# A change to a kernel

A Trainium2 kernel in raw Bass. Each change is traced through the code before it is run; then its result is given, and at the end why.

## The inputs

From the reference program:

~~~python
D_MODEL = 1024
BATCH = 1
SEQ = 256
DEPTH = 1
CTX_LEN = 256
GRID_W = 64
D_MIX = D_MODEL
ATTN_WIDTH = D_MIX // 2
SSM_WIDTH = D_MIX - ATTN_WIDTH
HEAD_DIM = 64
N_Q_HEADS = ATTN_WIDTH // HEAD_DIM
N_KV_HEADS = N_Q_HEADS // 4
KV_WIDTH = N_KV_HEADS * HEAD_DIM
Q_BLOCK = 128
ATTN_SCALE = HEAD_DIM ** -0.5
ROPE_THETA = 10000.0
ROPE_HALF = HEAD_DIM // 2
ROPE_FREQS = ROPE_HALF // 2
SSM_GROUP = 16
N_SSM_GROUPS = SSM_WIDTH // SSM_GROUP
SSM_STATE = 64
N_DIRS = 2
NORM_EPS = 1e-6
Q_END = ATTN_WIDTH
K_END = Q_END + KV_WIDTH
V_END = K_END + KV_WIDTH
GA_END = V_END + ATTN_WIDTH
U_END = GA_END + SSM_WIDTH
IN_WIDTH = U_END + SSM_WIDTH
kernel_name = 'hymba_gqa_s5_diffusion_layer'
~~~

The reference program's inputs, by name, type and shape:

~~~text
x: float32 [1, 256, 1024]
c: float32 [1, 1024]
ctx: float32 [1, 256, 1024]
c_ctx: float32 [1024]
w_ada: float32 [1, 1024, 3072]
b_ada: float32 [1, 3072]
pre_norm: float32 [1, 1024]
post_norm: float32 [1, 1024]
w_in: float32 [1, 1024, 2304]
q_norm: float32 [1, 64]
k_norm: float32 [1, 64]
ssm_lam_re: float32 [1, 2, 32, 64]
ssm_lam_im: float32 [1, 2, 32, 64]
ssm_log_dt: float32 [1, 2, 32]
ssm_b_re: float32 [1, 2, 32, 64, 16]
ssm_b_im: float32 [1, 2, 32, 64, 16]
ssm_c_re: float32 [1, 2, 32, 16, 64]
ssm_c_im: float32 [1, 2, 32, 16, 64]
ssm_d: float32 [1, 32, 16]
w_glu: float32 [1, 512, 512]
b_glu: float32 [1, 512]
w_out: float32 [1, 1024, 1024]
~~~

## The kernel

This version passes the check below. Parts that the changes do not touch are left out, as marked.

~~~python
from contextlib import ExitStack
import concourse.bass as bass
from concourse import mybir
ALU = mybir.AluOpType
ACT = mybir.ActivationFunctionType
F32 = mybir.dt.float32
F32R = mybir.dt.float32r
AX_X = mybir.AxisListType.X
P = 128
D = 1024
KT = D // P
S_LAT = 256
S_CTX = 256
TOK = S_CTX + S_LAT
HD = 64
NH = 8
NKV = 2
KEYT = TOK // P
EPS = 1e-6
G = 32
SP_ = 16
L = 8
NC = S_LAT // L
TAPS = L + 1
SEG = 4
NJ = NC // SEG
ROW = 2 * SEG * 2 * G
GW = G * SP_
SSM_N = 64
Q0, KV0, GA0, U0, GS0 = 0, 512, 768, 1280, 1792
BW = 256
BLK = KT * BW
SLOTS = 5
ADA = (0, 4, 1, 5, 2, 6, 3, 7)
STREAM = ([("ada", 0), ("ada", 4), ("u", 0), ("u", 1)] + [("ada", b) for b in ADA[2:]]
# ... lines 36 to 39 left out
SLOT = dict(zip(STREAM, (0, 1, 2, 3, 4, 0, 1, 4, 0, 1, 4, 0, 1, 2, 3, 4, 0, 1, 2, 3, 4, 0, 1, 2, 3, 4, 0, 1)))
BEFORE = {}
# ... lines 42 to 45 left out
def last_reader(key):
    kind, b = key
    if kind == "ada":
        return ("ada", ADA.index(b)) if b < 8 else ("gate", b - 8)
    return {"u": ("u", 3), "kv": ("kv", 3), "q": ("q", b), "ga": ("ga", 2 * b + 1),
            "gs": ("gs", 2 * b + 1), "T": ("y", 1), "glu": ("glu", 3)}[kind]
SPLIT = (("q", 0), ("q", 1), ("ga", 0), ("ga", 1), ("gs", 0), ("gs", 1))
USES = {}
RESULTS = {}
def _results():
    USES.clear()
    RESULTS.clear()
    def put(key, bank):
        USES[bank] = USES.get(bank, 0) + 1
        RESULTS[key] = (bank, USES[bank])
# ... lines 61 to 80 left out
    for n in range(2):
        put(("q", n), 5 + n)
    for n in range(4):
        put(("ga", n), (0, 1, 4, 7)[n])
    for n in range(4):
        put(("gs", n), (0, 1, 4, 7)[n])
    put(("kT", 0), 3)
    put(("qT", 0), 2)
    put(("qT", 1), 7)
    for n in range(2 * NH):
        put(("sc", n), 4 + n % 3)
        put(("pt", n), 2 + n % 2)
    for n in range(NH // 2):
        put(("o", n), 7)
    for kind, count in (("gate", 4), ("gb", 2), ("y", 2), ("yT", 2)):
        for n in range(count):
            put((kind, n), n % 2)
    for n in range(4):
        put(("glu", n), (0, 1, 6, 7)[n])
    for n in range(4):
        put(("out", n), (4, 5, 2, 3)[n])
_results()
BESIDE = [[("gate", 0), ("gate", 1)],
          [("gate", 2), ("gate", 3)], [], [], [], [], [("gb", 0)], [("gb", 1)], [("y", 0)], [], [("y", 1)]]
TWO_PI = 6.283185307179586
PI32 = 3.1415925
INV_2PI = 1.0 / TWO_PI
ROUND = 12582912.0
# ... lines 109 to 111 left out
MISC = 2
FIRST = {"cc": 2 * KT, "bias": 2 * KT, "pre": KT, "lam": 3 * G}
TABLES = {"quad": P, "id16": SP_, "d": 8, "bglu": 4, "rope": 4 * HD}
def bcast(ap, at, n):
    dims = [list(d) for d in ap.ap]
    dims.insert(at, [0, n])
    return bass.AP(ap.tensor, ap.offset, dims)
def columns(ap, widths):
    views, at = {}, 0
    for name, width in widths.items():
        views[name] = ap[:, at:at + width]
        at += width
    return views
def hymba_layer(nc, x, first_in, ctx_in, w_ada, b_ada_g, post, w_in, qk_norm, bc_in, w_glu, w_out,
                ident_in, tables_in, out):
    kernel_scratch = nc.dram_tensor("toeplitz_rows", [G, SP_, (2 * L - 1) * SP_], F32, kind="Internal")
    rows = kernel_scratch.ap()
    with ExitStack() as stack:
        def sb(name, *shape):
            return stack.enter_context(nc.sbuf_tensor(name, [P, *shape], F32))
        def sem(name):
            return stack.enter_context(nc.semaphore(name))
        def overlay(first, *rest):
            with nc.sbuf_tensor(first[0], [P, first[1]], first[2]) as under:
                pass
            return [under] + [stack.enter_context(nc.sbuf_tensor(name, [P, width], kind)) for name, width, kind in rest]
        ps = stack.enter_context(nc.psum_tensor("ps", [P, 8, 512], F32))
# ... lines 139 to 141 left out
        psi = sb("psi", 2, G, TAPS, SP_)
# ... lines 143 to 145 left out
        U = sb("U", G, 2 * NC)
# ... lines 147 to 149 left out
        V = sb("V", KEYT, NKV * HD)
        bc_mem = sb("bc_mem", 4, GW)
        bh = sb("bh", 2, GW + SP_)
# ... lines 153 to 160 left out
        ssq = sb("ssq", 40)
        rstd = sb("rstd", 40)
# ... lines 163 to 174 left out
        quad, id16, dcol, bglu, ropes = columns(tables, TABLES).values()
# ... lines 176 to 178 left out
        S = scan_mem[:, :].rearrange("p (j b s r g) -> p j b s r g", j=NJ, b=2, s=SEG, r=2)
# ... lines 180 to 196 left out
        merged = phi_mem[:, 0:2048].rearrange("p (k t) -> p k t", k=KT)
        hprev = phi_mem[:, 2048:4096].rearrange("p (c r g) -> p c r g", c=NC, r=2)
        PT = phi_mem[:, 4096:8192].rearrange("p (b h k t) -> p b h k t", b=2, h=2, k=KEYT)
        pool_t = pool_mem[:, 0:1024].rearrange("p (i n) -> p i n", i=2)
        m_rows = pool_mem[:, :].rearrange("p (g n) -> p g n", g=8)
        gate_m = bc_mem[:, 0:2, :].rearrange("p a b -> p (a b)")
        rot_b = gate_m[:, 0:640]
        post_b = bc_mem[:, 2:4, :].rearrange("p a b -> p (a b)")
        y_sb = hT_mem[:, 0:1024].rearrange("p (t g q) -> p t g q", g=8, t=L)
        yT = hT_mem[:, 1024:2048].rearrange("p (j t c) -> p j t c", j=4, t=L)
        gpost = hT_mem[:, 2048:3072]
        sig = hT_mem[:, 3072:4096].rearrange("p (i t c) -> p i t c", i=4, t=L)
        e_phi = kT[:, :].rearrange("p (t r g) -> p t r g", t=L, r=2)
# ... lines 210 to 216 left out
        skip = sb("skip", 8, SP_)
# ... lines 218 to 221 left out
        bank_drained = [sem(f"bank_drained{b}") for b in range(8)]
# ... lines 223 to 226 left out
        misc_loaded = sem("misc_loaded")
# ... lines 228 to 249 left out
        pool_consts = sem("pool_consts")
        psi_ready = sem("psi_ready")
        bblk_ready = sem("bblk_ready")
        skip_ready = sem("skip_ready")
        rows_written = sem("rows_written")
        ssqk_ready = sem("ssqk_ready")
        rstdqk_ready = sem("rstdqk_ready")
        w8_ready = sem("w8_ready")
        scan_step = sem("scan_step")
        carry_step = sem("carry_step")
        hprev_ready = sem("hprev_ready")
        qT_zeroed = sem("qT_zeroed")
        rot_ready = sem("rot_ready")
# ... lines 263 to 274 left out
        def filled(eng, key):
            bank, use = RESULTS[key]
            eng.wait_ge(bank_filled[bank], use)
            return bank
        def drained(eng, key):
            bank, use = RESULTS[key]
            eng.wait_ge(bank_drained[bank], use)
        def block_of(key):
            return ring[:, SLOT[key], :]
        def loaded(eng, key):
            eng.wait_ge(slot_loaded[SLOT[key]], LOADS[key])
        LOADS = {}
# ... lines 287 to 292 left out
        def _(sp):
            def cols(w, c0):
                return w.rearrange("(k p) n -> p k n", p=P)[:, :, c0:c0 + BW]
# ... lines 296 to 302 left out
            for key in STREAM:
# ... lines 304 to 313 left out
                if kind in sources:
                    w, c0 = sources[kind]
                    sp.dma_start(dst.rearrange("p (k n) -> p k n", k=KT), cols(w, c0 + b * BW)).then_inc(done, 16)
                elif kind == "glu":
                    sp.dma_start(dst.rearrange("p (k n) -> p k n", k=4),
# ... lines 319 to 339 left out
        def _(pool):
            steps = [0]
            def step(ins):
                steps[0] += 1
                ins.then_inc(pool_step, 1)
                return steps[0]
            pool.memset(silu_c[:, :, :], 0.0).then_inc(silu_zeroed, 1)
            pool.memset(mhalf[:, :], -0.5).then_inc(pool_consts, 1)
            pool.memset(bh[:, :, GW:GW + SP_], 0.0).then_inc(pool_consts, 1)
            pool.memset(pw[:, 0, 0, :], 1.0).then_inc(pool_consts, 1)
            pool.memset(pw[:, 0, 1, :], 0.0).then_inc(pool_consts, 1)
            pool.memset(qT[:, :, :], 0.0).then_inc(qT_zeroed, 1)
            def rsqrt(n0, n1, ready, count):
                s = step(pool.tensor_scalar(rstd[:, n0:n1], ssq[:, n0:n1], 1.0 / count, EPS, ALU.mult, ALU.add))
                pool.wait_ge(pool_step, s)
                pool.tensor_tensor(rstd[:, n0:n1], rstd[:, n0:n1], mhalf[:, 0:n1 - n0], ALU.pow).then_inc(ready, 1)
            pool.wait_ge(pool_consts, 4)
            for half in range(2):
# ... lines 358 to 364 left out
            def cmat(ap, g0):
                return bcast(ap[:, g0 * SP_:(g0 + 4) * SP_].rearrange("p (g q) -> p g q", g=4), 2, L)
            def power(r, g0):
                return bcast(e_psi[:, :, r, g0:g0 + 4].rearrange("p t g -> p g t"), 3, SP_)
            def spread_b():
                filled(pool, ("xT", KT - 1))
                s = step(pool.memset(b_blk[:, :, :, :], 0.0))
                pool.wait_ge(pool_step, s)
                for r in range(2):
                    for d in range(2):
                        pool.tensor_copy(b_blk[d * 64:(d + 1) * 64, r, :, d * SP_:(d + 1) * SP_],
                                         bh[d * 64:(d + 1) * 64, r, 0:GW].rearrange("p (g q) -> p g q", g=G))\
                            .then_inc(bblk_ready, 1)
                        pool.wait_ge(bblk_ready, 2 * r + d + 1)
# ... lines 379 to 394 left out
            pool.wait_ge(pool_step, steps[0])
            pool.tensor_copy(psi[:, 1, :, 0, :], neg_c[:, 1, :].rearrange("p (g q) -> p g q", g=G)).then_inc(psi_ready, 1)
            pool.wait_ge(psi_ready, 1)
            pool.dma_start(post_b, bass.AP(post.tensor, post.offset, [[0, P], [1, D]])).then_inc(post_loaded, 16)
            pool.wait_ge(misc_loaded, 16 * MISC)
            pool.tensor_tensor(skip[:, :, :], bcast(dcol[:, :], 2, SP_), bcast(id16[:, :], 1, 8), ALU.mult)\
                .then_inc(skip_ready, 1)
            pool.wait_ge(h_high_ready, 1)
            pool.tensor_tensor(h_low, hT[:, :, S_CTX:TOK], h_high.bitcast(F32), ALU.subtract).then_inc(h_low_ready, 1)
            for n, key in enumerate(SPLIT):
                if n == 4:
                    pool.wait_ge(ssqk_ready, 3)
                    rsqrt(4, 28, rstdqk_ready, HD)
                pool.wait_ge(w_high_ready, n + 1)
                pool.tensor_tensor(ring_low[SLOT[key]][:, :], block_of(key), w_high[n % 3].bitcast(F32), ALU.subtract)\
                    .then_inc(w_low_ready, 1)
            pool.wait_ge(hprev_ready, 8)
            pool.dma_start(brow, bass.AP(b_ada_g.tensor, b_ada_g.offset, [[0, P], [1, D]])).then_inc(brow_loaded, 16)
            for t in range(2):
# ... lines 414 to 416 left out
        def _(act):
            def load(dst, src, s):
                act.dma_start(dst, src).then_inc(s, 16)
# ... lines 420 to 429 left out
            for i in range(4):
                act.wait_ge(xc_loaded[i], 16)
                if i:
                    act.wait_ge(ssx_ready, i)
                act.activation(phi_mem[:, 0:1024], xc[:, i, :], ACT.Square, accum_out=ssq[:, i:i + 1]).then_inc(ssx_ready, 1)
            def copy_xT(k):
                bank = filled(act, ("xT", k))
                act.activation(hT[:, k, :], ps[:, bank, :], ACT.Copy).then_inc(bank_drained[bank], 1)
            def copy_ada(b):
                bank = filled(act, ("ada", b))
                if b >= 2:
                    filled(act, ("mT", b - 2))
                act.activation(m_ada[:, b % 2, :], ps[:, bank, 0:BW], ACT.Copy).then_inc(bank_drained[bank], 1)
            def copy_phi(n):
                for h in range(2):
                    bank = filled(act, ("phi", n, h))
                    act.activation(phi[:, 4 * n + 2 * h:4 * n + 2 * h + 2, :, :].rearrange("p g r n -> p (g r n)"),
                                   ps[:, bank, :], ACT.Copy).then_inc(bank_drained[bank], 1)
            act.wait_ge(ssx_ready, 4)
            copy_ada(0)
# ... lines 450 to 458 left out
            for t in range(4):
                bank = filled(act, ("u", t))
                act.activation(u_sb[:, :, t, :], ps[:, bank, :].rearrange("p (g q) -> p g q", g=G), ACT.Copy)\
                    .then_inc(bank_drained[bank], 1)
            copy_phi(3)
            for n in range(8):
                bank = filled(act, ("UT", n))
                v = ps[0:64, bank, :].rearrange("p (g c t) -> p t g c", g=4, t=2)
                act.activation(U[0:64, 4 * n:4 * n + 4, :], v[:, 0], ACT.Copy)
                act.activation(U[64:128, 4 * n:4 * n + 4, :], v[:, 1], ACT.Copy).then_inc(bank_drained[bank], 1)
            copy_phi(4)
            def copy_lags():
                for h in range(2):
                    bank = filled(act, ("M", h))
                    act.activation(m_rows[:, 4 * h:4 * h + 4, SP_:TAPS * SP_],
                                   ps[:, bank, :].rearrange("p (g n) -> p g n", g=4), ACT.Copy).then_inc(bank_drained[bank], 1)
            def copy_sums():
                act.wait_ge(w8_ready, 1)
                for n in range(8):
                    bank = filled(act, ("S", n))
                    r, g0 = n // 4, (n % 4) * 8
                    act.activation(S[:, :, :, :, r, g0:g0 + 8].rearrange("p j b s g -> p g (b s) j"),
                                   ps[:, bank, :].rearrange("p (g s j) -> p g s j", g=8, j=NJ), ACT.Copy)\
                        .then_inc(bank_drained[bank], 1)
            chain = [0]
            def act_chain(ins):
                chain[0] += 1
                ins.then_inc(act_step, 1)
                act.wait_ge(act_step, chain[0])
            def split(n):
                loaded(act, SPLIT[n])
                for key in ((("S", 6), ("S", 7)), (("kv", 3),), (("kv", 3),), (("q", 1),), (("q", 1),), (("ga", 1),))[n]:
                    filled(act, key)
                if n in (1, 2):
                    act.wait_ge(h_low_ready, 1)
                act.activation(w_high[n % 3], block_of(SPLIT[n]), ACT.Copy).then_inc(w_high_ready, 1)
            for n in range(4):
                if n == 3:
# ... lines 497 to 499 left out
                    filled(act, ("S", 7))
                    act.activation(h_high, hT[:, :, S_CTX:TOK], ACT.Copy).then_inc(h_high_ready, 1)
                    split(0)
                    copy_lags()
                bank = filled(act, ("kv", n))
                dst = kc_raw[:, n, :] if n < 2 else raw[:, n - 2, 512:640]
                act_chain(act.activation(dst, ps[:, bank, 0:P], ACT.Copy))
                act.activation(V[:, n, :], ps[:, bank, P:2 * P], ACT.Copy).then_inc(bank_drained[bank], 1)
                if n < 3:
                    copy_phi(5 + n)
            split(1)
            for n in range(4):
                for h in range(NKV):
# ... lines 513 to 515 left out
                    if (n, h) == (3, 1):
                        ins.then_inc(ssqk_ready, 1)
                    else:
                        act_chain(ins)
            split(2)
            for t in range(2):
                bank = filled(act, ("q", t))
                act.activation(raw[:, t, 0:512], ps[:, bank, :], ACT.Copy).then_inc(bank_drained[bank], 1)
            split(3)
            split(4)
            for gate, kind in ((ga, "ga"), (gs, "gs")):
                for n in range(4):
                    bank = filled(act, (kind, n))
                    act.activation(gate[:, n, :], ps[:, bank, 0:S_LAT], ACT.Silu).then_inc(bank_drained[bank], 1)
                    if kind == "ga" and n == 1:
                        split(5)
            bank = filled(act, ("kT", 0))
            act.activation(kT[:, :], ps[:, bank, :], ACT.Copy).then_inc(bank_drained[bank], 1)
            act.wait_ge(qT_zeroed, 1)
            for t in range(2):
                bank = filled(act, ("qT", t))
                for half in range(2):
                    rows_ = slice(64 * half, 64 * half + 64)
# ... lines 539 to 542 left out
                    else:
                        ins.then_inc(bank_drained[bank], 1)
            def copy_pt(n):
                bank = filled(act, ("pt", n))
                h, t = n // 2, n % 2
                if h >= 4:
                    act.wait_ge(bank_filled[7], RESULTS[("o", h // 2 - 2)][1])
                act.activation(PT[:, (h // 2) % 2, h % 2, :, t * P:(t + 1) * P],
                               ps[:, bank, :].rearrange("p (k t) -> p k t", k=KEYT), ACT.Copy).then_inc(bank_drained[bank], 1)
            def copy_gates(s):
                for kind, n in BESIDE[s]:
                    if kind == "gate":
                        bank = filled(act, ("gate", n))
                        if n == 0:
                            act.wait_ge(rot_ready, 6)
                        act.activation(gate_m[:, n * BW:(n + 1) * BW], ps[:, bank, 0:BW], ACT.Copy)\
                            .then_inc(bank_drained[bank], 1)
            copy_gates(0)
            for s in range(NH + 1):
                if s < NH:
                    for t in range(2):
                        n = 2 * s + t
                        bank = filled(act, ("sc", n))
                        act.wait_ge(max_ready, n + 1)
# ... lines 567 to 570 left out
                        act.activation(prob[:, n % 4, :], ps[:, bank, :], ACT.Exp, bias=nmax[:, n:n + 1],
                                       accum_out=rsum[:, n:n + 1]).then_inc(bank_drained[bank], 1)
                copy_gates(s + 1)
                if s >= 1:
                    copy_pt(2 * s - 2)
                    copy_pt(2 * s - 1)
            for h in range(2):
                bank = filled(act, ("y", h))
                act.activation(y_sb[:, :, 4 * h:4 * h + 4, :].rearrange("p t g q -> p g t q"), ps[:, bank, :].rearrange("p (g t q) -> p g t q", g=4, t=L),
                               ACT.Gelu_apprx_tanh).then_inc(bank_drained[bank], 1)
            for n in range(4):
                bank = filled(act, ("glu", n))
                act.activation(sig[:, n], ps[:, bank, 0:S_LAT].rearrange("p (t c) -> p t c", t=L), ACT.Sigmoid,
                               bias=bglu[:, n:n + 1]).then_inc(sig_ready, 1)
            for n in range(4):
                bank = filled(act, ("out", n))
                if n:
                    act.wait_ge(sso_ready, n)
                act.activation(sq_out[:, :], ps[:, bank, :], ACT.Square, accum_out=ssq[:, 28 + n:29 + n]).then_inc(sso_ready, 1)
        @block.vector
        def _(dve):
            steps = [0]
            def step(ins):
                steps[0] += 1
                ins.then_inc(dve_step, 1)
                return steps[0]
            def settle(s=None):
                dve.wait_ge(dve_step, steps[0] if s is None else s)
            tt = dve.tensor_tensor
            ts = dve.tensor_scalar
# ... lines 601 to 662 left out
            def double(tab, n):
                m = min(n, tab.shape[1] - 1 - n)
                t4 = [vt[:, i, 0:m * G].rearrange("p (e g) -> p e g", g=G) for i in range(4)]
                cmul(tab[:, n + 1:n + 1 + m, 0, :], tab[:, n + 1:n + 1 + m, 1, :], tab[:, 1:1 + m, 0, :], tab[:, 1:1 + m, 1, :],
                     bcast(tab[:, n, 0, :], 1, m), bcast(tab[:, n, 1, :], 1, m), t4)
                settle()
# ... lines 669 to 675 left out
            def gq(ap):
                return ap.rearrange("p (g q) -> p g q", g=G)
# ... lines 678 to 697 left out
            def ada_reduce(n):
                b = ADA[n]
                bank = filled(dve, ("mT", n))
                dve.tensor_reduce(red[:, b, :, :], ps[:, bank, 0:2 * P].rearrange("p (f j v) -> p f v j", f=2, j=4)[:, :, 0:2, :],
                                  AX_X, ALU.add).then_inc(bank_drained[bank], 1)
# ... lines 703 to 717 left out
            def discretise_b():
                tmp = [vt[:, i, :].rearrange("p (g q) -> p g q", g=G) for i in range(4)]
                dve.wait_ge(bc_loaded, 16)
                cmul(gq(bh[:, 0, 0:GW]), gq(bh[:, 1, 0:GW]), bcast(sm(20), 2, SP_), bcast(sm(21), 2, SP_),
                     gq(bc_mem[:, 0, :]), gq(bc_mem[:, 1, :]), tmp, last=bh_ready)
                dve.wait_ge(bh_ready, 1)
# ... lines 724 to 735 left out
            def as_matrix(m, re, im):
                step(dve.tensor_copy(m[:, 0, :], re))
                step(dve.tensor_copy(m[:, 2, :], im))
                step(ts(m[:, 1, :], im, -1.0, None, ALU.mult))
                settle()
# ... lines 741 to 751 left out
            def chunk(mat, b, prev, here, out_, signal, done):
                p_, q_ = prod[:, 0:4 * b, :], qsum[:, 0:2 * b, :]
                matv = bcast(mat[:, :, :].rearrange("p (o k) g -> p o (k g)", o=2), 1, b)
                pk = p_.rearrange("p (b k) g -> p k b g", k=2)
                tt(p_.rearrange("p (b o k) g -> p b o (k g)", b=b, o=2), matv,
                   bcast(prev.rearrange("p (b n) -> p b n", b=b), 2, 2), ALU.mult).then_inc(signal, 1)
                dve.wait_ge(signal, done + 1)
                tt(q_, pk[:, 0], pk[:, 1], ALU.add).then_inc(signal, 1)
                dve.wait_ge(signal, done + 2)
                tt(out_, here, q_.rearrange("p b g -> p (b g)"), ALU.add).then_inc(signal, 1)
            chunk(a4, nb, scan_mem[:, 0:ROW], scan_mem[:, ROW:2 * ROW], scan_mem[:, ROW:2 * ROW], scan_step, 0)
            with dve.Fori(1, NJ - 1) as j:
# ... lines 764 to 769 left out
            for m in range(2 * SEG - 2):
                b, sg = (m + 1) // SEG, (m + 1) % SEG
                if m:
                    dve.wait_ge(carry_step, 3 * m)
                chunk(a64, 1, before, flat(S[:, NJ - 1, b, sg]), flat(carry[:, m]), carry_step, 3 * m)
                before = flat(carry[:, m])
            dve.wait_ge(carry_step, 3 * (2 * SEG - 2))
            fixed = [0]
            def fix_up(part):
                r, stage = part // 3, part % 3
                hr, hi = (bcast(carry[:, SEG - 2:, x_, :], 1, NJ) for x_ in range(2))
                wr, wi = (bcast(w8[:, 0:NJ, x_, :], 2, SEG) for x_ in range(2))
                t1, t2 = S[:, :, 0, :, 0, :], S[:, :, 0, :, 1, :]
                hp = hprev.rearrange("p (s j) r g -> p j s r g", s=SEG)
                if stage == 0:
                    a, b = ((hr, hi), (hi, hr))[r]
                    if r == 1:
                        dve.wait_ge(hprev_ready, 4)
                    step(tt(t1, wr, a, ALU.mult))
                    fixed[0] = step(tt(t2, wi, b, ALU.mult))
                elif stage == 1:
                    settle(fixed[0])
                    fixed[0] = step(tt(t1, t1, t2, ALU.subtract if r == 0 else ALU.add))
                if stage:
                    d, j_first, j_rest, order = ((0, 0, slice(1, NJ), slice(None)),
                                                 (1, NJ - 1, slice(NJ - 2, None, -1), slice(None, None, -1)))[stage - 1]
                    settle(fixed[0])
                    h = slice(64 * d, 64 * d + 64)
                    dve.tensor_copy(hp[h, j_first, order, r, :], t1[h, 0]).then_inc(hprev_ready, 1)
                    tt(hp[h, j_rest, order, r, :], t1[h, 1:NJ], S[h, 0:NJ - 1, 1, :, r, :], ALU.add).then_inc(hprev_ready, 1)
            for t in range(2):
                drained(dve, ("q", t))
                sq = rot_a if t == 0 else rot_b
                step(tt(sq[:, 0:512], raw[:, t, 0:512], raw[:, t, 0:512], ALU.mult))
                settle()
                dve.tensor_reduce(ssq[:, 4 + 10 * t:12 + 10 * t], sq[:, 0:512].rearrange("p (h d) -> p h d", h=8), AX_X, ALU.add)\
                    .then_inc(ssqk_ready, 1)
            for part in range(6):
                fix_up(part)
            bank = filled(dve, ("M0", 0))
            dve.wait_ge(skip_ready, 1)
            tt(m_rows[:, :, 0:SP_], ps[:, bank, 0:8 * SP_].rearrange("p (g n) -> p g n", g=8), skip[:, :, :], ALU.add)\
                .then_inc(bank_drained[bank], 1)
            dve.wait_ge(misc_loaded, 16 * MISC)
            step(ts(gains[:, 0, :], gains[:, 0, :], float(HD) ** -0.5, None, ALU.mult))
            settle()
            dve.wait_ge(ssqk_ready, 3)
            dve.wait_ge(rstdqk_ready, 1)
            for t in range(2):
                k3 = kc_raw[:, t, :].rearrange("p (h d) -> p h d", h=NKV)
                step(tt(k3, k3, bcast(rstd[:, 24 + 2 * t:26 + 2 * t], 2, HD), ALU.mult))
                settle()
                tt(k3, k3, bcast(gains[:, 1, :], 1, NKV), ALU.mult).then_inc(rot_ready, 1)
            for t in range(2):
                h3 = raw[:, t, :].rearrange("p (h d) -> p h d", h=10)
# ... lines 825 to 837 left out
                settle()
                tt(raw[:, t, 0:512].rearrange("p (i half d) -> p half i d", half=2, d=HD),
                   rot_a[:, 0:512].rearrange("p (half i d) -> p half i d", half=2, d=HD),
                   rot_b[:, 0:512].rearrange("p (half i d) -> p half i d", half=2, d=HD), ALU.add).then_inc(rot_ready, 1)
                tt(raw[:, t, 512:640], rot_a[:, 512:640], rot_b[:, 512:640], ALU.add).then_inc(rot_ready, 1)
                dve.wait_ge(rot_ready, 4 + 2 * t)
            def norm(n):
                bank, use = RESULTS[("sc", n)]
                dve.wait_ge(bank_drained[bank], use)
                step(dve.reciprocal(rinv[:, n:n + 1], rsum[:, n:n + 1]))
                settle()
                ts(prob[:, n % 4, :], prob[:, n % 4, :], rinv[:, n:n + 1], None, ALU.mult).then_inc(prob_ready, 1)
            def merge_attn(i):
                bank = filled(dve, ("o", i))
                if i == 0:
                    for n in range(4):
                        drained(dve, ("ga", n))
                tt(merged[:, i, :], ps[:, bank, 0:S_LAT], ga[:, i, :], ALU.mult).then_inc(bank_drained[bank], 1)
            for s in range(NH + 2):
                if s < NH:
                    for t in range(2):
                        n = 2 * s + t
                        bank = filled(dve, ("sc", n))
                        dve.tensor_reduce(nmax[:, n:n + 1], ps[:, bank, :], AX_X, ALU.max, negate=True).then_inc(max_ready, 1)
                    norm(2 * s)
                    norm(2 * s + 1)
                for kind, h in BESIDE[s + 1]:
                    if kind == "gb":
# ... lines 866 to 868 left out
                        c = slice(512 * h, 512 * h + 512)
                        tt(gpost[:, c], ps[:, bank, :], brow[:, c], ALU.add).then_inc(bank_drained[bank], 1)
                        drained(dve, ("gb", h))
                        tt(gpost[:, c], gpost[:, c], post_b[:, c], ALU.mult).then_inc(gpost_ready, 1)
                if s >= 3 and s % 2 == 1:
                    merge_attn((s - 3) // 2)
            for h in range(2):
                bank = filled(dve, ("yT", h))
                dve.tensor_copy(yT[:, :, 4 * h:4 * h + 4, :].rearrange("p j t c -> p t j c"),
                                ps[:, bank, :].rearrange("p (t j c) -> p t j c", t=4, j=4)).then_inc(bank_drained[bank], 1)
            for n in range(4):
                drained(dve, ("gs", n))
# ... lines 881 to 906 left out
        def _(pe):
            mm = pe.matmul
            def free(key):
                bank, use = RESULTS[key]
                if use > 1:
                    pe.wait_ge(bank_drained[bank], use - 1)
                return bank
            def fill(ins, bank):
                ins.then_inc(bank_filled[bank], 1)
            def ada(n, key, b):
                bank = free(key)
                loaded(pe, ("ada", b))
                w = block_of(("ada", b)).rearrange("p (k n) -> p k n", k=KT)
                for k in range(KT):
                    j = k % 4
                    last = mm(ps[32 * j:32 * j + 32, bank, 0:BW], silu_c[:, k, :], w[:, k, :], start=k < 4, stop=k >= 4)
                fill(last, bank)
            def turn_ada(n):
                bank = free(("mT", n))
                drained(pe, ("ada", n))
                for f in range(2):
                    last = pe.transpose(ps[:, bank, f * P:(f + 1) * P], m_ada[:, n % 2, f * P:(f + 1) * P], ident[:, :])
                fill(last, bank)
            def turn_x(k):
                bank = free(("xT", k))
                for i in range(4):
                    if k == 0:
                        pe.wait_ge(xn_ready, i + 1)
                    last = pe.transpose(ps[:, bank, i * P:(i + 1) * P], xc[:, i, k * P:(k + 1) * P], ident[:, :])
                fill(last, bank)
            pe.wait_ge(ident_loaded, 16)
            pe.wait_ge(silu_ready, 1)
            def turn_phi(n):
                pe.wait_ge(phiT_ready, 2 * n + 2)
                for h in range(2):
                    bank = free(("phi", n, h))
                    for i in range(4):
                        g, r = 2 * h + i // 2, i % 2
                        last = pe.transpose(ps[:, bank, i * P:(i + 1) * P],
                                            phiT[:, n % 2, g, r].rearrange("p t q -> p (t q)"), ident[:, :])
                    fill(last, bank)
            def project_u(pair, b):
                if b == 0:
                    pe.wait_ge(h_ready, 4 * pair + 4)
                loaded(pe, ("u", b))
                w = block_of(("u", b)).rearrange("p (k n) -> p k n", k=KT)
                for t in range(4):
                    bank = free(("u", t)) if pair == 0 and b == 0 else RESULTS[("u", t)][0]
                    for k in (2 * pair, 2 * pair + 1):
                        last = mm(ps[:, bank, b * BW:(b + 1) * BW], hT[:, k, t::4], w[:, k, :],
                                  start=k == 0 and b == 0, stop=k == KT - 1 and b == 1)
                    if pair == 3 and b == 1:
                        fill(last, bank)
            def ada_block(n):
                ada(n, ("ada", n), ADA[n])
# ... lines 962 to 1002 left out
            def project(key, wkey, c0, off=0, done=True):
                bank, use = RESULTS[key]
                if off == 0:
                    free(key)
                loaded(pe, wkey)
                w = block_of(wkey).rearrange("p (k n) -> p k n", k=KT)
                for k in range(KT):
                    last = mm(ps[:, bank, off:off + BW], hT[:, k, c0:c0 + P], w[:, k, :], start=k == 0, stop=k == KT - 1)
                if done:
                    fill(last, bank)
# ... lines 1013 to 1049 left out
            def parts(wkey):
                n = SPLIT.index(wkey)
                high = w_high[n % 3].rearrange("p (k n) -> p k n", k=KT)
                low = ring_low[SLOT[wkey]][:, :].rearrange("p (k n) -> p k n", k=KT)
                return n, ((h_high, high), (h_low, high), (h_high, low))
            def wait_part(n, part):
                pe.wait_ge((w_high_ready, h_low_ready, w_low_ready)[part], (n + 1, 1, n + 1)[part])
            for b in range(2):
                n, products = parts(("q", b))
                for t in range(2):
                    bank = free(("q", t)) if b == 0 else RESULTS[("q", t)][0]
                    for part, (h, w) in enumerate(products):
                        if t == 0:
                            wait_part(n, part)
                        for k in range(KT):
                            last = mm(ps[:, bank, b * BW:(b + 1) * BW], h[:, k, t * P:(t + 1) * P], w[:, k, :],
# ... lines 1066 to 1068 left out
            for kind in ("ga", "gs"):
                for i in range(4):
# ... lines 1071 to 1073 left out
                    for part, (h, w) in enumerate(products):
                        if i % 2 == 0:
                            wait_part(n, part)
                        for k in range(KT):
                            last = mm(ps[:, bank, 0:S_LAT], w[:, k, c0:c0 + P], h[:, k, :],
                                      start=part == 0 and k == 0, stop=part == 2 and k == KT - 1)
                    fill(last, bank)
            bank = free(("kT", 0))
            pe.wait_ge(rot_ready, 2)
            for n in range(4):
                if n == 2:
                    pe.wait_ge(rot_ready, 6)
                src = kc_raw[:, n, :] if n < 2 else raw[:, n - 2, 512:640]
                last = pe.transpose(ps[:, bank, n * P:(n + 1) * P], src, ident[:, :])
# ... lines 1088 to 1093 left out
            def scores(n):
                h, t = n // 2, n % 2
                bank = free(("sc", n))
                if n == 0:
                    drained(pe, ("kT", 0))
                    drained(pe, ("qT", 0))
                    drained(pe, ("qT", 1))
                fill(mm(ps[:, bank, :], qT[:, h, t * P:(t + 1) * P], kT[:, :], start=True, stop=True), bank)
            def turn_probs(n):
                bank = free(("pt", n))
                pe.wait_ge(prob_ready, n + 1)
                for k in range(KEYT):
                    last = pe.transpose(ps[:, bank, k * P:(k + 1) * P], prob[:, n % 4, k * P:(k + 1) * P], ident[:, :])
                fill(last, bank)
            def attend(i):
                bank = free(("o", i))
                for n in range(4 * i, 4 * i + 4):
                    drained(pe, ("pt", n))
                kv = i // 2
                for k in range(KEYT):
                    for e in range(2):
                        last = mm(ps[64 * e:64 * e + 64, bank, 0:S_LAT], V[:, k, kv * HD:(kv + 1) * HD], PT[:, i % 2, e, k, :],
                                  start=k == 0, stop=k == KEYT - 1)
                fill(last, bank)
            def gate_rows(h):
                bank = free(("gb", h))
                if h == 0:
                    for n in range(4):
                        drained(pe, ("gate", n))
                    pe.wait_ge(misc_loaded, 16 * MISC)
                c = slice(512 * h, 512 * h + 512)
                fill(mm(ps[:, bank, :], quad[:, :], gate_m[:, c], start=True, stop=True), bank)
            def ssm_out(h):
                bank = free(("y", h))
                if h == 0:
                    pe.wait_ge(hprev_ready, 8)
                    loaded(pe, ("T", 0))
                    loaded(pe, ("T", 1))
                for i in range(4):
                    for part in range(3):
                        for j in range(4):
                            g = 8 * j + 4 * h + i
                            if part < 2:
                                a, b = hprev[:, :, part, g], psi[:, part, g, 1:TAPS, :]
                            else:
                                T = block_of(("T", g // 16)).rearrange("p (g n) -> p g n", g=16)
                                a, b = U[:, g, NC:2 * NC], T[:, g % 16, :]
                            last = mm(ps[32 * j:32 * j + 32, bank, i * P:(i + 1) * P], a, b, start=part == 0, stop=part == 2)
                fill(last, bank)
            def beside(s):
                for kind, n in BESIDE[s]:
                    if kind == "gate":
                        ada(n, ("gate", n), 8 + n)
                    elif kind == "gb":
                        gate_rows(n)
                    else:
                        ssm_out(n)
            beside(0)
            for s in range(NH + 2):
                if s < NH:
                    scores(2 * s)
                    scores(2 * s + 1)
                beside(s + 1)
                if 1 <= s <= NH:
# ... lines 1158 to 1203 left out
def kernel(x, c, ctx, c_ctx, w_ada, b_ada, pre_norm, post_norm, w_in, q_norm, k_norm,
# ... lines 1205 to 1213 left out
    def states(a):
        a = np.asarray(a)[0]
        return np.moveaxis(a, 2, 1).reshape(P, -1)
# ... lines 1217 to 1225 left out
    quad = np.zeros((P, P), f)
# ... lines 1227 to 1246 left out
    for name, a in arrays.items():
        arrays[name] = np.ascontiguousarray(a)
        args[name] = nc.dram_tensor(name, arrays[name].shape, F32, kind="ExternalInput").ap()
    args["out"] = nc.dram_tensor("out", (S_LAT, D), F32, kind="ExternalOutput").ap()
# ... lines 1251 to 1254 left out
~~~

## The check

Each version is built for the chip and then run in the instruction-level simulator with its race detector on. The run must end, and the outputs must be finite and agree with the reference within bounds. A version can fail by a data race, a semaphore race, a deadlock, NaN or inf, wrong values, a read of memory that it has not written, or a refusal by the build. The simulator fills memory that was never written with NaN and refuses most reads of bytes that still belong to an earlier tile.

## Change 1, to the kernel above

~~~diff
--- before.py
+++ after.py
@@ -84,6 +84,8 @@
         put(("ga", n), (0, 1, 4, 7)[n])
     for n in range(4):
         put(("gs", n), (0, 1, 4, 7)[n])
+    for n in range(4):
+        put(("gate", n), n % 2)
     put(("kT", 0), 3)
     put(("qT", 0), 2)
     put(("qT", 1), 7)
@@ -92,7 +94,7 @@
         put(("pt", n), 2 + n % 2)
     for n in range(NH // 2):
         put(("o", n), 7)
-    for kind, count in (("gate", 4), ("gb", 2), ("y", 2), ("yT", 2)):
+    for kind, count in (("gb", 2), ("y", 2), ("yT", 2)):
         for n in range(count):
             put((kind, n), n % 2)
     for n in range(4):
@@ -200,7 +202,7 @@
         pool_t = pool_mem[:, 0:1024].rearrange("p (i n) -> p i n", i=2)
         m_rows = pool_mem[:, :].rearrange("p (g n) -> p g n", g=8)
         gate_m = bc_mem[:, 0:2, :].rearrange("p a b -> p (a b)")
-        rot_b = gate_m[:, 0:640]
+        rot_b = bh[:, :, :].rearrange("p r n -> p (r n)")[:, 0:640]
         post_b = bc_mem[:, 2:4, :].rearrange("p a b -> p (a b)")
         y_sb = hT_mem[:, 0:1024].rearrange("p (t g q) -> p t g q", g=8, t=L)
         yT = hT_mem[:, 1024:2048].rearrange("p (j t c) -> p j t c", j=4, t=L)
@@ -253,7 +255,8 @@
         skip_ready = sem("skip_ready")
         rows_written = sem("rows_written")
         ssqk_ready = sem("ssqk_ready")
-        rstdqk_ready = sem("rstdqk_ready")
+        meansq_ready = sem("meansq_ready")
+        rms_ready = sem("rms_ready")
         w8_ready = sem("w8_ready")
         scan_step = sem("scan_step")
         carry_step = sem("carry_step")
@@ -402,9 +405,6 @@
             pool.wait_ge(h_high_ready, 1)
             pool.tensor_tensor(h_low, hT[:, :, S_CTX:TOK], h_high.bitcast(F32), ALU.subtract).then_inc(h_low_ready, 1)
             for n, key in enumerate(SPLIT):
-                if n == 4:
-                    pool.wait_ge(ssqk_ready, 3)
-                    rsqrt(4, 28, rstdqk_ready, HD)
                 pool.wait_ge(w_high_ready, n + 1)
                 pool.tensor_tensor(ring_low[SLOT[key]][:, :], block_of(key), w_high[n % 3].bitcast(F32), ALU.subtract)\
                     .then_inc(w_low_ready, 1)
@@ -529,6 +529,17 @@
                     act.activation(gate[:, n, :], ps[:, bank, 0:S_LAT], ACT.Silu).then_inc(bank_drained[bank], 1)
                     if kind == "ga" and n == 1:
                         split(5)
+                        act.wait_ge(meansq_ready, 1)
+                        act.activation(rstd[:, 4:28], ssq[:, 4:28], ACT.Sqrt).then_inc(rms_ready, 1)
+            def copy_gates(s):
+                for kind, n in BESIDE[s]:
+                    if kind == "gate":
+                        bank = filled(act, ("gate", n))
+                        if n == 0:
+                            act.wait_ge(carry_step, 3 * (2 * SEG - 2))
+                        act.activation(gate_m[:, n * BW:(n + 1) * BW], ps[:, bank, 0:BW], ACT.Copy)\
+                            .then_inc(bank_drained[bank], 1)
+            copy_gates(0)
             bank = filled(act, ("kT", 0))
             act.activation(kT[:, :], ps[:, bank, :], ACT.Copy).then_inc(bank_drained[bank], 1)
             act.wait_ge(qT_zeroed, 1)
@@ -549,15 +560,6 @@
                     act.wait_ge(bank_filled[7], RESULTS[("o", h // 2 - 2)][1])
                 act.activation(PT[:, (h // 2) % 2, h % 2, :, t * P:(t + 1) * P],
                                ps[:, bank, :].rearrange("p (k t) -> p k t", k=KEYT), ACT.Copy).then_inc(bank_drained[bank], 1)
-            def copy_gates(s):
-                for kind, n in BESIDE[s]:
-                    if kind == "gate":
-                        bank = filled(act, ("gate", n))
-                        if n == 0:
-                            act.wait_ge(rot_ready, 6)
-                        act.activation(gate_m[:, n * BW:(n + 1) * BW], ps[:, bank, 0:BW], ACT.Copy)\
-                            .then_inc(bank_drained[bank], 1)
-            copy_gates(0)
             for s in range(NH + 1):
                 if s < NH:
                     for t in range(2):
@@ -797,6 +799,10 @@
                     h = slice(64 * d, 64 * d + 64)
                     dve.tensor_copy(hp[h, j_first, order, r, :], t1[h, 0]).then_inc(hprev_ready, 1)
                     tt(hp[h, j_rest, order, r, :], t1[h, 1:NJ], S[h, 0:NJ - 1, 1, :, r, :], ALU.add).then_inc(hprev_ready, 1)
+            bank = filled(dve, ("M0", 0))
+            dve.wait_ge(skip_ready, 1)
+            tt(m_rows[:, :, 0:SP_], ps[:, bank, 0:8 * SP_].rearrange("p (g n) -> p g n", g=8), skip[:, :, :], ALU.add)\
+                .then_inc(bank_drained[bank], 1)
             for t in range(2):
                 drained(dve, ("q", t))
                 sq = rot_a if t == 0 else rot_b
@@ -804,17 +810,16 @@
                 settle()
                 dve.tensor_reduce(ssq[:, 4 + 10 * t:12 + 10 * t], sq[:, 0:512].rearrange("p (h d) -> p h d", h=8), AX_X, ALU.add)\
                     .then_inc(ssqk_ready, 1)
-            for part in range(6):
+            dve.wait_ge(ssqk_ready, 3)
+            ts(ssq[:, 4:28], ssq[:, 4:28], 1.0 / HD, EPS, ALU.mult, ALU.add).then_inc(meansq_ready, 1)
+            for part in range(3):
                 fix_up(part)
-            bank = filled(dve, ("M0", 0))
-            dve.wait_ge(skip_ready, 1)
-            tt(m_rows[:, :, 0:SP_], ps[:, bank, 0:8 * SP_].rearrange("p (g n) -> p g n", g=8), skip[:, :, :], ALU.add)\
-                .then_inc(bank_drained[bank], 1)
             dve.wait_ge(misc_loaded, 16 * MISC)
             step(ts(gains[:, 0, :], gains[:, 0, :], float(HD) ** -0.5, None, ALU.mult))
             settle()
-            dve.wait_ge(ssqk_ready, 3)
-            dve.wait_ge(rstdqk_ready, 1)
+            dve.wait_ge(rms_ready, 1)
+            step(dve.reciprocal(rstd[:, 4:28], rstd[:, 4:28]))
+            settle()
             for t in range(2):
                 k3 = kc_raw[:, t, :].rearrange("p (h d) -> p h d", h=NKV)
                 step(tt(k3, k3, bcast(rstd[:, 24 + 2 * t:26 + 2 * t], 2, HD), ALU.mult))
@@ -841,6 +846,8 @@
                    rot_b[:, 0:512].rearrange("p (half i d) -> p half i d", half=2, d=HD), ALU.add).then_inc(rot_ready, 1)
                 tt(raw[:, t, 512:640], rot_a[:, 512:640], rot_b[:, 512:640], ALU.add).then_inc(rot_ready, 1)
                 dve.wait_ge(rot_ready, 4 + 2 * t)
+            for part in range(3, 6):
+                fix_up(part)
             def norm(n):
                 bank, use = RESULTS[("sc", n)]
                 dve.wait_ge(bank_drained[bank], use)
@@ -1078,6 +1085,40 @@
                             last = mm(ps[:, bank, 0:S_LAT], w[:, k, c0:c0 + P], h[:, k, :],
                                       start=part == 0 and k == 0, stop=part == 2 and k == KT - 1)
                     fill(last, bank)
+            def gate_rows(h):
+                bank = free(("gb", h))
+                if h == 0:
+                    for n in range(4):
+                        drained(pe, ("gate", n))
+                    pe.wait_ge(misc_loaded, 16 * MISC)
+                c = slice(512 * h, 512 * h + 512)
+                fill(mm(ps[:, bank, :], quad[:, :], gate_m[:, c], start=True, stop=True), bank)
+            def ssm_out(h):
+                bank = free(("y", h))
+                if h == 0:
+                    pe.wait_ge(hprev_ready, 8)
+                    loaded(pe, ("T", 0))
+                    loaded(pe, ("T", 1))
+                for i in range(4):
+                    for part in range(3):
+                        for j in range(4):
+                            g = 8 * j + 4 * h + i
+                            if part < 2:
+                                a, b = hprev[:, :, part, g], psi[:, part, g, 1:TAPS, :]
+                            else:
+                                T = block_of(("T", g // 16)).rearrange("p (g n) -> p g n", g=16)
+                                a, b = U[:, g, NC:2 * NC], T[:, g % 16, :]
+                            last = mm(ps[32 * j:32 * j + 32, bank, i * P:(i + 1) * P], a, b, start=part == 0, stop=part == 2)
+                fill(last, bank)
+            def beside(s):
+                for kind, n in BESIDE[s]:
+                    if kind == "gate":
+                        ada(n, ("gate", n), 8 + n)
+                    elif kind == "gb":
+                        gate_rows(n)
+                    else:
+                        ssm_out(n)
+            beside(0)
             bank = free(("kT", 0))
             pe.wait_ge(rot_ready, 2)
             for n in range(4):
@@ -1115,40 +1156,6 @@
                         last = mm(ps[64 * e:64 * e + 64, bank, 0:S_LAT], V[:, k, kv * HD:(kv + 1) * HD], PT[:, i % 2, e, k, :],
                                   start=k == 0, stop=k == KEYT - 1)
                 fill(last, bank)
-            def gate_rows(h):
-                bank = free(("gb", h))
-                if h == 0:
-                    for n in range(4):
-                        drained(pe, ("gate", n))
-                    pe.wait_ge(misc_loaded, 16 * MISC)
-                c = slice(512 * h, 512 * h + 512)
-                fill(mm(ps[:, bank, :], quad[:, :], gate_m[:, c], start=True, stop=True), bank)
-            def ssm_out(h):
-                bank = free(("y", h))
-                if h == 0:
-                    pe.wait_ge(hprev_ready, 8)
-                    loaded(pe, ("T", 0))
-                    loaded(pe, ("T", 1))
-                for i in range(4):
-                    for part in range(3):
-                        for j in range(4):
-                            g = 8 * j + 4 * h + i
-                            if part < 2:
-                                a, b = hprev[:, :, part, g], psi[:, part, g, 1:TAPS, :]
-                            else:
-                                T = block_of(("T", g // 16)).rearrange("p (g n) -> p g n", g=16)
-                                a, b = U[:, g, NC:2 * NC], T[:, g % 16, :]
-                            last = mm(ps[32 * j:32 * j + 32, bank, i * P:(i + 1) * P], a, b, start=part == 0, stop=part == 2)
-                fill(last, bank)
-            def beside(s):
-                for kind, n in BESIDE[s]:
-                    if kind == "gate":
-                        ada(n, ("gate", n), 8 + n)
-                    elif kind == "gb":
-                        gate_rows(n)
-                    else:
-                        ssm_out(n)
-            beside(0)
             for s in range(NH + 2):
                 if s < NH:
                     scores(2 * s)
~~~

### Trace

1. The hunks in order.
 - `_results`: the four ("gate", n) puts on banks 0 and 1 move ahead of kT.
 - `rot_b`: from `gate_m` (bc_mem) to the first 640 words of `bh`.
 - Semaphores: `rstdqk_ready` goes; `meansq_ready` and `rms_ready` come.
 - Pool: the wait `ssqk_ready` 3 and `rsqrt(4, 28, ...)` are removed from n == 4.
 - Act: after split(5), a wait on `meansq_ready` and a Sqrt of ssq[4:28] into rstd[4:28].
 - Act: `copy_gates` moves before the kT copy; its wait becomes `carry_step` 18.
 - Vector: the M0 add moves before the q squares; a mean-square op is added; fix_up 0-2 stay before the rotation and 3-5 go after it; a reciprocal is added.
 - PE: `beside` and its helpers move, and `beside(0)` runs before the kT transposes.

2. Bank numbering. Banks 0 and 1 are used by gs 0, gs 1, then gate 0..3, then gb, y, yT. The puts jumped over are kT (3), qT (2, 7), sc (4-6), pt (2, 3) and o (7). None is on bank 0 or 1, so every (bank, use) pair is what it was before. Closed.

3. PE and Act order around the gates. PE now issues gs 0..3, gate 0, gate 1, kT, qT. Gate 0 waits in `free` for bank 0's drain of gs 0; gate 1 for gs 1. Act drains gs 0..3, then runs `copy_gates(0)` (BESIDE[0] is gates 0 and 1), then copies kT. The orders agree. Gates 2 and 3 come at `beside(1)` and `copy_gates(1)`, with gate 2 needing bank 0's gate 0 drained.

4. Can PE hang on `loaded(pe, ("ada", 8))`? Part of STREAM is left out. `last_reader` maps ada 8 and above to gates; T needs the lag rows, which need M0, and M0 is drained earlier now. No printed line makes this load depend on kT, qT or the rotation. No cycle is visible.

5. gate_m is written by Act earlier. Old protection: `rot_ready` 6, since rot_b lay there. A remaining reader printed is `discretise_b`, taking bc_mem[:, 0] and [:, 1] on Vector. It ends in `dve.wait_ge(bh_ready, 1)`, so those reads are complete before Vector goes on. `carry_step`: m = 0 brings it to 3, m = 3 to 12, m = 5 to 18; 3 * (2*SEG - 2) = 18. Only Vector increments it, and it is later in Vector's program than discretise_b. post_b is bc_mem[:, 2:4], disjoint. Ordered by that wait.

6. rot_b in `bh`. bh is 2 * 528 = 1056 contiguous words, so 0:640 fits. First write: the t = 1 square, rot_b[:, 0:512], after `drained(dve, ("q", 1))`. Does anyone still read bh? Printed readers are Pool's `spread_b` copies, each followed by a wait on `bblk_ready`. phi_batch and the lag matmuls are partly left out.
 PE's part: the lags lie before the q block, and q 1's fill follows them. The Trainium skill's TensorE page says matmuls start and complete in program order, so q 1 filled means the lags finished reading. Act's q copy waits on that fill and Vector on the drain.
 Pool's part: q needs `h_low_ready`, which Pool raises after `psi_ready` and after waiting `pool_step` for its own steps. phi products reach PE through `phiT_ready`. Every reader the printed lines imply is before the write, and no later use of bh is printed.

7. Vector's rot_b reuse. The square is settled; the reduce raises `ssqk_ready`; Vector waits for 3 before the mean square, hence before the rotation overwrites rot_b. In order.

8. The norm path. `ssqk_ready` gets 1 from Act (the last of its k squares; earlier ones go through `act_chain`, which waits) and 2 from Vector: total 3. Columns: q at 4:12 and 14:22, context k at 24:28, as rstd[24 + 2t] shows; 4:28 covers all. The op makes ssq/64 + EPS in place, Act takes the square root, Vector waits `rms_ready`, takes the reciprocal in place, settles, then multiplies. That equals the old pow -0.5. Sqrt and reciprocal are the pair the Trainium skill names for this on ScalarE and VectorE. Operands are SBUF float32, legal on both engines.

9. Does Act's wait for `meansq_ready` hang? Act stands after ga 1 and split(5). Vector needs q 0 and q 1 drained (earlier in Act), M0 filled, `skip_ready`, and `ssqk_ready` 3 (Act's share is before split(2)). `skip_ready` is raised by Pool before its h_high wait. M0 on PE: the stretch from q through ga, gs, the gates and kT has only gaps of three lines, which the q, ga and gs loops need, so M0 sits in the left-out lines before q. Then it does not wait for ga 2. PE may stall at gs 2 on bank 4 until Act drains ga 2, but nothing Vector needs is behind it. No cycle.

10. Pool's removed wait. It ordered the low part of SPLIT[4], and what follows, after Vector's q squares. Now `w_high_ready` 5 orders it, from Act's split(4). Does ring_low need Vector's ordering? ring_low's readers are PE. SLOT gives gs 1 a slot that q may have held, and split(5) waits for ga 1 filled, after PE's q matmuls. Its backing storage is left out; no printed line puts it over Vector's scan buffers. Left open only to that extent.

11. M0 add moved up. It writes m_rows[:, :, 0:16] in pool_mem, which pool_t shares. M0 filled follows PE's read of psi, which Pool announces with `psi_ready` after its `pool_step` wait; Vector has also passed the scan, which needs the S sums made from phi. Act's `copy_lags` writes columns 16 on, disjoint. One PSUM input and one SBUF input are legal.

12. Split fix_up. Parts 0-2 give `hprev_ready` 4; part 3 waits for 4; parts 4 and 5 give 8. `settle(fixed[0])` names a dve_step count, which only rises, so the rotation's steps between do no harm. w8, carry and S are not written by the printed rotation lines; rot_a was already written before fix_up in the passing version. PE's ssm_out and Pool's brow load still wait for 8.

13. What now overlaps parts 3-5? Act's kT and qT copies and PE's transposes and scores, among others. kT shares with e_phi, which fix_up does not read; nor does fix_up read qT, zeroed at the start. PT (phi_mem 4096 on) and merged (0:2048) miss hprev (2048:4096). Exp into prob waits for `max_ready`, raised by a Vector reduce queued behind fix_up; the skill calls that queue strict FIFO. Where prob lies is left out, and nothing printed makes it collide.

14. Weighing. No cycle, miscount or changed value was found. The riskiest new access is the write of rot_b over bh, closed by `drained(dve, ("q", t))` at t = 1 behind PE's in-order lags and by Pool's `h_low_ready`. Remaining doubt is in unseen overlays, chiefly ring_low and prob, which would show as a race. The forecast is a pass.

Verdict before the run: it passes the check (chance of passing: 86 in 100).

### Result

The version passed the check.

## Why change 1 passed

A near version deadlocked:

~~~text
DeadlockException: Deadlock detected!
simulate(): machine quiescent with 46 timeline(s) still parked — deadlock:
  core 0 I-1066: parked on SemWait { wait: SyncWait { sync_type: semaphore, id: 157, ant_name: Some("rstdqk_ready"), wait_mode: sem_ge_imm, wait_value: Some(1), wait_reg: None }, receive_overhead_ns: 7 }
  core 0 I-133: parked on SemWait { wait: SyncWait { sync_type: semaphore, id: 105, ant_name: Some("bank_filled0"), wait_mode: sem_ge_imm, wait_value: Some(16), wait_reg: None }, receive_overhead_ns: 0 }
[cut]
~~~

From that version to this one (the hunks that bear on the fault; 2 others are left out):

~~~diff
--- before.py
+++ after.py
@@ -405,7 +406,4 @@
             pool.tensor_tensor(h_low, hT[:, :, S_CTX:TOK], h_high.bitcast(F32), ALU.subtract).then_inc(h_low_ready, 1)
             for n, key in enumerate(SPLIT):
-                if n == 6:
-                    pool.wait_ge(ssqk_ready, 3)
-                    rsqrt(4, 28, rstdqk_ready, HD)
                 pool.wait_ge(w_high_ready, n + 1)
                 pool.tensor_tensor(ring_low[SLOT[key]][:, :], block_of(key), w_high[n % 3].bitcast(F32), ALU.subtract)\
@@ -532,4 +530,6 @@
                     if kind == "ga" and n == 1:
                         split(5)
+                        act.wait_ge(meansq_ready, 1)
+                        act.activation(rstd[:, 4:28], ssq[:, 4:28], ACT.Sqrt).then_inc(rms_ready, 1)
             def copy_gates(s):
                 for kind, n in BESIDE[s]:
@@ -811,11 +811,14 @@
                 dve.tensor_reduce(ssq[:, 4 + 10 * t:12 + 10 * t], sq[:, 0:512].rearrange("p (h d) -> p h d", h=8), AX_X, ALU.add)\
                     .then_inc(ssqk_ready, 1)
-            for part in range(6):
+            dve.wait_ge(ssqk_ready, 3)
+            ts(ssq[:, 4:28], ssq[:, 4:28], 1.0 / HD, EPS, ALU.mult, ALU.add).then_inc(meansq_ready, 1)
+            for part in range(3):
                 fix_up(part)
             dve.wait_ge(misc_loaded, 16 * MISC)
             step(ts(gains[:, 0, :], gains[:, 0, :], float(HD) ** -0.5, None, ALU.mult))
             settle()
-            dve.wait_ge(ssqk_ready, 3)
-            dve.wait_ge(rstdqk_ready, 1)
+            dve.wait_ge(rms_ready, 1)
+            step(dve.reciprocal(rstd[:, 4:28], rstd[:, 4:28]))
+            settle()
             for t in range(2):
                 k3 = kc_raw[:, t, :].rearrange("p (h d) -> p h d", h=NKV)
~~~

The easiest place to break is Vector's wait for the q and k norm factor. Vector stops at `dve.wait_ge(rms_ready, 1)`, and the value must come from another engine that can get there. It does: `act.activation(rstd[:, 4:28], ssq[:, 4:28], ACT.Sqrt).then_inc(rms_ready, 1)` runs after `act.wait_ge(meansq_ready, 1)`, and Vector raises `meansq_ready` before it waits. Act's share of `ssqk_ready` comes before `split(2)`, so neither engine waits for something behind its own wait.

The near version took the factor from Pool, under `if n == 6:` inside `for n, key in enumerate(SPLIT)`. SPLIT has six entries, so n runs from 0 to 5 and the body is never traced. No `rstdqk_ready` increment then exists, while Vector keeps `dve.wait_ge(rstdqk_ready, 1)`. The message names exactly that wait, for value 1. The rule is from the code: a wait needs an increment that is emitted.

The second parked wait, `bank_filled0` for 16, is likely downstream of it; its engine is not printed.

The kernel before the change used `if n == 4:`, which is reached, and that protected the same Vector wait.

The trace in hindsight. The forecast was right. Steps 8 and 9 decided it: the `ssqk_ready` count of 3 and the absence of a cycle through `meansq_ready` and `rms_ready`.



Some steps rested on left-out lines. Step 9 placed M0 by the size of the gaps. Step 11 took M0's reads of psi as given, and step 6 inferred phi's and the lags' readers of `bh`. Step 10 left `ring_low`'s storage open and step 13 prob's. Step 12 cited rot_a's earlier write, which covered only 512 of its 640 columns.

The pass settles for the simulator that these places give no race or deadlock in this version; no chip run is shown.

To carry over. When a change moves a semaphore's producer under a loop condition or to another engine, check that the loop index reaches that condition, and that the new producer's own waits do not lie behind the consumer's wait.
